# A change to a kernel

A Trainium2 kernel in raw Bass. Each change is traced through the code before it is run; then its result is given, and at the end why.

## The inputs

From the reference program:

~~~python
D_MODEL = 1024
BATCH = 1
SEQ = 512
DEPTH = 1
D_MIX = D_MODEL
SB_HEADS = 8
SB_HEAD_DIM = 64
SB_WIDTH = SB_HEADS * SB_HEAD_DIM
RW_HEADS = 8
RW_HEAD_DIM = 64
RW_WIDTH = RW_HEADS * RW_HEAD_DIM
LORA_W = 64
LORA_A = 64
LORA_G = 128
RW_IN = 3 * RW_WIDTH + LORA_W + LORA_A + LORA_G
SB_IN = 3 * SB_WIDTH
N_IN = SB_IN + RW_IN
Q_BLOCK = 128
N_GROUPS = 4
EXPERTS_PER_GROUP = 8
N_EXPERTS = N_GROUPS * EXPERTS_PER_GROUP
TOP_K_IN_GROUP = 2
D_EXPERT = 256
RMS_EPS = 1e-6
GN_EPS = 64e-5
HEAD_DIM = 64
A_Q_HEADS = 8
A_KV_HEADS = 2
A_WINDOW = 128
B_GROUPS = ((128, 1), (512, 4), (2048, 16))
B_HEADS_PER_GROUP = 8
A_WIDTH = A_Q_HEADS * HEAD_DIM
B_WIDTH = B_HEADS_PER_GROUP * HEAD_DIM
N_BRANCHES = 2
N_BUCKETS = 32
MAX_DISTANCE = 1024
REL_HEADS = A_Q_HEADS + len(B_GROUPS) * B_HEADS_PER_GROUP
IN_WIDTH = sum(PROJ_SIZES)
EPS = 1e-6
NEG_INF = -1e30
_drawn_inputs = setup_inputs
def setup_inputs(seed=0):
    out = dict(first_inputs(seed))
    for name, value in second_inputs(seed + 1).items():
        if name != "x":
            out[name + "_2"] = value
    return out
def setup_inputs(seed=0):
    import zlib
    import numpy as np
    out = dict(_drawn_inputs(seed))
    spreads = {}
    factors = {'sb_out_g': 3.172,
     'rw_w2': 4.104,
     'rw_a0': 3.041,
     'rw_k_k': 3.72,
     'rw_k_a': 4.116,
     'rw_ln_w': 3.579,
     'rw_ln_b': 4.055,
     'router_grp_b': 6.473,
     'router_exp_b': 5.078,
     'final_norm_g': 2.838,
     'norm_gain_2': 8.0,
     'q_norm_a_2': 8.0,
     'k_norm_a_2': 8.0,
     'q_norm_b_2': 8.0,
     'k_norm_b_2': 8.0,
     'sink_a_2': 8.0,
     'b_merge_2': 8.0}
    for name, (base, spread) in spreads.items():
        noise = np.random.default_rng([zlib.crc32(name.encode()), seed]).standard_normal(out[name].shape)
        drawn = base * np.exp(spread * noise) if base else spread * noise
        out[name] = jnp.asarray(drawn.astype(out[name].dtype))
    for name, factor in factors.items():
        out[name] = (out[name] * factor).astype(out[name].dtype)
    return out
~~~

## The kernel

This version passes the check below. Parts that the changes do not touch are left out, as marked.

~~~python
from contextlib import ExitStack
import numpy as np
import concourse.bass as bass
from concourse import mybir
F32 = mybir.dt.float32
F32R = mybir.dt.float32r
I32 = mybir.dt.int32
ALU = mybir.AluOpType
ACT = mybir.ActivationFunctionType
AX_X = mybir.AxisListType.X
P = 128
S = 512
# ... lines 13 to 18 left out
FT = HW // P
# ... lines 20 to 27 left out
CH = 64
NC = S // CH
LEVELS = 6
# ... lines 31 to 33 left out
DE = 256
# ... lines 35 to 67 left out
    def sem(self, name):
        self.own.append(self.nc.alloc_semaphore(name))
        return self.own[-1]
# ... lines 71 to 76 left out
def make_masks(pool, made, const):
# ... lines 78 to 95 left out
    for l in range(LEVELS):
        m = 1 << l
        lv = wide[:, l, :]
# ... lines 99 to 107 left out
        step(pool.tensor_copy(const["level"][b:b + CH, :, :], wide[b:b + CH, :, b:b + CH]))
        step(pool.tensor_copy(const["chunk_causal"][b:b + CH, :, :], cm[b:b + CH, :, b:b + CH]))
        step(pool.tensor_copy(const["eye"][b:b + CH, :], const["ident"][b:b + CH, b:b + CH]))
class Setup:
    def __init__(self, s, A, const, bank):
        self.A, self.const, self.bank = A, const, bank
# ... lines 114 to 129 left out
        const, ident = self.const, self.const["ident"]
# ... lines 131 to 153 left out
        const, par = self.const, self.const["par"]
# ... lines 155 to 162 left out
class Features:
    def __init__(self, s, tag, src, scale, gain, dst, const, banks, diag):
        self.src, self.scale, self.gain, self.dst, self.const, self.banks = src, scale, gain, dst, const, banks
# ... lines 166 to 185 left out
    def low(self, dve, k):
        dve.wait_ge(self.high_st, k + 1)
        dve.scalar_tensor_tensor(out=self.dst[1][:, k, :], in0=self.banks[k % len(self.banks)][:, :], scalar=self.gain_col(k),
                                 in1=self.dst[0][:, k, :], op0=ALU.mult, op1=ALU.subtract).then_inc(self.low_st, 1)
UNIT = 256
# ... lines 191 to 194 left out
class EarlyFeatures:
    def __init__(self, s, A, const, um, tmp, banks, H, made):
        self.made = made
        self.A, self.const, self.um, self.tmp, self.banks, self.H = A, const, um, tmp, banks, H
# ... lines 199 to 210 left out
    def make_starts(self, pool):
        pool.memset(self.starts[:, :], 1.0).then_inc(self.started, 1)
        pool.wait_ge(self.started, 1)
        pool.memset(self.starts[:, 0:S:CH], 0.0).then_inc(self.started, 1)
# ... lines 215 to 342 left out
            def _(sp):
                sp.wait_ge(setup.padded, 1)
                setup.load(sp, 0, 8)
                wts.load(sp, 0)
                setup.load(sp, 8, len(PARAM_ROWS))
                wts.load(sp, 1)
                for i in range(2, NU):
                    wts.load(sp, i)
                    if i == 3:
                        early.load(sp)
# ... lines 353 to 400 left out
            def _(pool):
                setup.make(pool)
                make_masks(pool, masks_made, const)
                early.make_starts(pool)
# ... lines 405 to 500 left out
class SplitWeights:
# ... lines 502 to 506 left out
        self.tag, self.part = tag, None
# ... lines 508 to 512 left out
        self.part = [[p[:, i] for i in range(2)] for p in both]
# ... lines 514 to 520 left out
    def split_high(self, act, n):
# ... lines 522 to 529 left out
        act.activation(self.part[0][n % 2], self.slot(n), ACT.Copy).then_inc(self.high, 1)
    def split_low(self, dve, n):
# ... lines 532 to 536 left out
        dve.tensor_tensor(self.part[1][n % 2], self.slot(n), self.part[0][n % 2],
                          ALU.subtract).then_inc(self.low, 1)
# ... lines 539 to 544 left out
def stick_breaking(nc, const, qk, v, raw, um, R, H):
# ... lines 546 to 548 left out
    with Scope(nc) as s:
# ... lines 550 to 578 left out
        with nc.Block() as block:
            @block.tensor
            def _(pe):
# ... lines 582 to 620 left out
                for f in range(FT):
                    if f >= 2:
                        pe.wait_ge(bonus_st, f - 1)
                    pe.matmul(avt[f % 2][:, :], const["heads"][:, :], R["bonus"][:, f, :], start=True, stop=True).then_inc(bz, 1)
# ... lines 625 to 639 left out
            def _(dve):
                def softplus(h):
                    dve.wait_ge(l_ready, h + 1)
                    if h >= 2:
                        dve.wait_ge(suf_ready, 3 * (h - 1))
                    dve.scalar_tensor_tensor(out=spl[:, h % 2, :], in0=zt[h % 2][:, 0:N], scalar=0.0, in1=ln[:, h % 2, :],
                                             op0=ALU.max, op1=ALU.add).then_inc(sp_ready, 1)
                def mask(h):
                    z, neg = zt[h % 2], const["neg_causal"][:, :]
                    last = z[:, S:S + 2 * 3 * P].rearrange("p (a n) -> p a n", a=2)[:, :, 0:P]
                    for n, (d, m) in enumerate(((z[:, 2 * S:2 * S + P], neg), (last, twice(neg)), (z[:, 0:P], neg))):
                        dve.wait_ge(suf_ready, 3 * h + n + 1)
                        dve.tensor_tensor(d, d, m, ALU.add).then_inc(neg_ready, 1)
                dve.tensor_tensor(R["bh"][:, :, :], R["bh"][:, :, :], H["cum"], ALU.mult).then_inc(steps, 1)
                for f in range(FT):
                    dve.wait_ge(bz, f + 1)
                    dve.tensor_tensor(R["bonus"][:, f, :], avt[f % 2][:, :], vT[:, f, :], ALU.mult).then_inc(bonus_st, 1)
                mid = R["mid"].rearrange("p (f c) -> p f c", c=NC)
                dve.tensor_tensor(R["step"], mid[:, :, 0:NC - 1], mid[:, :, 1:NC], ALU.mult).then_inc(steps, 1)
                softplus(0)
                for h in range(NH):
                    mask(h)
                    if h + 1 < NH:
                        softplus(h + 1)
                norm.scale(dve, 0)
                norm.scale(dve, 1)
            @block.gpsimd
            def _(pool):
                for h in range(NH):
                    pool.wait_ge(sp_ready, h + 1)
                    sp, a = spl[:, h % 2, :], acc[:, h % 2, :]
                    for d in diagonals(sp):
                        pool.tensor_tensor(d, d, twice(const["causal"][:, 0, :]), ALU.mult).then_inc(masked, 1)
                    pool.wait_ge(masked, 2 * (h + 1))
                    pool.tensor_tensor(a[:, 0:P], blk(sp, 2, 3), blk(sp, 3), ALU.add).then_inc(summed, 1)
                    pool.tensor_tensor(a[:, P:2 * P], blk(sp, 1, 2, 3), blk(sp, 2, 2, 3), ALU.add).then_inc(summed, 1)
                    pool.wait_ge(summed, 3 * h + 1)
                    pool.tensor_tensor(a[:, 2 * P:3 * P], blk(sp, 1, 3), a[:, 0:P], ALU.add).then_inc(summed, 1)
# ... lines 678 to 718 left out
        self.const, self.x, self.first = const, x, tiles[0]
# ... lines 720 to 739 left out
        dve.scalar_tensor_tensor(out=self.x[:, f, :], in0=self.x[:, f, :], scalar=par_col(self.const, PARAM_AT["sb_out_g"] + f),
                                 in1=self.rs[:, i, :], op0=ALU.mult, op1=ALU.mult).then_inc(self.scaled, 1)
def rwkv_chunks(nc, A, const, um, R, scratch, heads):
    G = 2 * TT
    vT = um[:, 2 * FT:3 * FT, :]
    with Scope(nc) as s:
# ... lines 746 to 753 stand in the diff
        sc_bank = l_bank
        kk_st = s.sem("kk_tokens_stored")
        tok_ready, tok_st = s.sem("tokens_turned"), s.sem("tokens_stored")
        sc_ready, sc_st = s.sem("scores_ready"), s.sem("scores_stored")
        bv_ready, bv_st = s.sem("bv_ready"), s.sem("bv_stored")
        u_ready, u_st = s.sems("u_ready", 2), s.sems("u_stored", 2)
        xu_ready, ux_ready = s.sems("xu_ready", 2), s.sems("ux_ready", 2)
        x_st, xt_st = s.sems("x_stored", 2), s.sems("xt_stored", 2)
        gh_ready, gh_st = s.sem("gh_ready"), s.sem("gh_stored")
        qo_ready, mn_ready = s.sem("q_o_ready"), s.sem("m_n_ready")
        q_st, o_st, m_st, n_st = s.sem("q_stored"), s.sem("o_stored"), s.sem("m_stored"), s.sem("n_stored")
        norm = HeadNorm(s, const, heads, (2, 3))
# ... lines 766 to 771 stand in the diff
            return row.rearrange("p (c h t) -> p c h t", h=2, t=CH)[:, :, h, :]
        with nc.Block() as block:
            @block.sync
            def _(sp):
                sp.dma_start(R["g2"], A["rw_g2"][0]).then_inc(g2_in, 16)
                sp.wait_ge(g2_in, 16)
            @block.tensor
            def _(pe):
                def scores(f):
# ... lines 781 to 784 left out
                    for r in range(2):
                        if f % 2:
                            pe.wait_ge(sc_st, 4 * (f - 1) + 2 * r + 2)
                        for p in (2 * r, 2 * r + 1):
                            for j, src in enumerate((R["bh"], R["kh"])):
                                for h, hs in halves:
                                    for odd in range(2):
                                        at = (p % 2) * 4 * CH + j * 2 * CH
                                        m = pe.matmul(sc_bank[r][odd][hs, at:at + 2 * CH], src[head(odd), f, p * P + h * CH:p * P + (h + 1) * CH],
                                                      R["kr"][head(odd), :, TT * f + p, hs], start=True, stop=True)
                        m.then_inc(sc_ready, 1)
                def turn_tokens(f):
                    for p in range(TT):
# ... lines 798 to 804 left out
                        for j, src in enumerate((R["kr"][:, 0, i, :], vT[:, f, ps], R["bh"][:, f, ps], R["kh"][:, f, ps])):
                            m = pe.transpose(f_bank[p % 2][:, j * P:(j + 1) * P], src, ident)
                        m.then_inc(tok_ready, 1)
                def key_values(f):
# ... lines 809 to 814 left out
                    if f >= 2:
                        pe.wait_ge(bv_st, f - 1)
                        pe.wait_ge(m_st, 2 * (f - q))
                        pe.wait_ge(n_st, f - q)
                    for g in range(G):
                        for h, hs in halves:
# ... lines 821 to 847 stand in the diff
                    pe.wait_ge(xt_st[q], LEVELS * (f // 2 + 1))
                    pe.wait_ge(bv_st, f + 1)
                    for r in range(2):
                        for g in range(4 * r, 4 * r + 4):
                            for h, hs in halves:
                                m = pe.matmul(bank[r][hs, (g % 4) * P:(g % 4 + 1) * P], xt[hs, q, g, :], tok[hs, q, g // 2, KK:BV + 1, head(g)],
                                              start=True, stop=True)
                        m.then_inc(gh_ready, 1)
                def outputs(f):
                    q = f % 2
                    bank = f_bank if q else l_bank[0]
                    pe.wait_ge(gh_st, 2 * f + 2)
                    for g in range(G):
                        p, at = g // 2, (g // 2) * 2 * CH
                        for h, hs in halves:
                            qo = bank[h][head(g), at:at + 2 * CH]
                            pe.matmul(qo[:, 0:CH], gh[hs, q, g, 0, :], sc[hs, q, g, 1, :], start=True, stop=True)
                            pe.matmul(qo[:, CH:2 * CH], gh[hs, q, g, 1, :], sc[hs, q, g, 1, :], start=True, stop=False)
                            m = pe.matmul(qo[:, CH:2 * CH], tok[hs, q, p, V, head(g)], sc[hs, q, g, 3, :], start=False, stop=True)
                    m.then_inc(qo_ready, 1)
                def states(f):
# ... lines 869 to 872 left out
                    for g in range(G):
                        p, at = g // 2, (g // 2) * 2 * HD
                        for h, hs in halves:
                            mn = s_bank[h][head(g), at:at + 2 * HD]
                            pe.matmul(mn[:, 0:HD], gh[hs, q, g, 0, :], tok[hs, q, p, B, head(g)], start=True, stop=True)
                            pe.matmul(mn[:, HD:2 * HD], tok[hs, q, p, B, head(g)], gh[hs, q, g, 1, :], start=True, stop=False)
                            m = pe.matmul(mn[:, HD:2 * HD], tok[hs, q, p, K, head(g)], tok[hs, q, p, V, head(g)], start=False, stop=True)
# ... lines 880 to 886 left out
                for i in range(FT // 2):
# ... lines 888 to 894 left out
                    states(f)
                    outputs(f + 1)
                    if more:
                        scores(f + 2)
                    states(f + 1)
                    if more:
# ... lines 901 to 906 stand in the diff
                    for p in range(TT):
                        i = TT * f + p
                        act.wait_ge(tok_ready, i + 1)
                        if f >= 2:
                            act.wait_ge(mn_ready, f - 1)
                        bank = f_bank[p % 2][:, :].rearrange("p (j n) -> p j n", j=4)
# ... lines 913 to 917 left out
                def store_corrections(f):
                    bank = l_bank[1] if f % 2 else f_bank
                    for r in range(2):
                        act.wait_ge(gh_ready, 2 * f + r + 1)
                        act.activation(gh[:, f % 2, 4 * r:4 * r + 4, :, :].rearrange("p g k n -> p (g k n)"), bank[r][:, :], ACT.Copy,
                                       scale=-1.0).then_inc(gh_st, 1)
                def store_outputs(f):
                    bank = f_bank if f % 2 else l_bank[0]
                    for h, hs in halves:
                        act.wait_ge(q_st, 2 * f + h + 1)
                        act.activation(by_half(R["o"][:, f, :], h), bank[h][:, :].rearrange("p (c k t) -> p c k t", c=TT, k=2)[:, :, 1, :],
                                       ACT.Copy).then_inc(o_st, 1)
                def store_states(f):
                    for h, hs in halves:
                        act.wait_ge(m_st, 2 * f + h + 1)
                        for p in range(TT):
                            c, at = 2 * p + h, p * 2 * HD + HD
                            ins = act.activation(R["mn"][:, NC * f + c, 1, :], s_bank[h][:, at:at + HD], ACT.Copy,
                                                 scale=R["step"][:, f, c:c + 1] if c < NC - 1 else 1.0)
# ... lines 937 to 958 left out
            def _(dve):
                def mask_scores(f):
                    mask = const["chunk_causal"][:, :, :].rearrange("p k t -> p (k t)").unsqueeze(1).to_broadcast([P, 2, 4 * CH])
                    for r in range(2):
                        dve.wait_ge(sc_ready, 2 * f + r + 1)
                        if f >= 2:
                            dve.wait_ge(mn_ready, f - 1)
                        for odd in range(2):
                            g = 4 * r + odd
                            dve.tensor_tensor(sc[:, f % 2, g:g + 3:2, :, :].rearrange("p g k t -> p g (k t)"),
                                              sc_bank[r][odd][:, :].rearrange("p (g x) -> p g x", g=2), mask, ALU.mult).then_inc(sc_st, 1)
# ... lines 970 to 993 stand in the diff
                    for h, hs in halves:
                        dve.tensor_tensor(by_half(R["q"][:, f, :], h), bank[h][:, :].rearrange("p (c k t) -> p c k t", c=TT, k=2)[:, :, 0, :],
                                          R["kr"][:, 1, TT * f:TT * (f + 1), hs], ALU.add).then_inc(q_st, 1)
                def finish_states(f):
                    dve.wait_ge(mn_ready, f + 1)
                    for h, hs in halves:
                        dve.tensor_tensor(R["mn"][:, NC * f + h:NC * (f + 1):2, 0, :],
                                          s_bank[h][:, :].rearrange("p (c k n) -> p c k n", c=TT, k=2)[:, :, 0, :],
                                          eye[:, :].unsqueeze(1).to_broadcast([P, TT, HD]), ALU.add).then_inc(m_st, 1)
# ... lines 1003 to 1017 left out
def rwkv_output(nc, const, um, R, mixT, next_w):
    with Scope(nc) as s:
# ... lines 1020 to 1033 left out
        mn = R["mn"][:, :, :, :].rearrange("p (f c) k n -> p f c k n", c=NC)
        def state(c, f):
            return mn[:, f, 0, 1, :] if c == 1 else st[:, c, f, :]
        with nc.Block() as block:
            @block.sync
            def _(sp):
                for n in range(2):
                    next_w.load(sp, n)
            @block.tensor
            def _(pe):
                for c in range(1, NC - 1):
                    for f in range(FT):
                        if c > 1:
                            pe.wait_ge(zs, FT * (c - 2) + f + 1)
                        for b in (0, HD):
                            m = pe.matmul(z_bank[f][b:b + HD, 0:HD], R["mn"][b:b + HD, f * NC + c, 0, :],
                                          state(c, f)[b:b + HD, :], start=True, stop=True)
                        m.then_inc(step_ready, 1)
                    if c <= FT:
                        if c > 2:
                            pe.wait_ge(gate_st, c - 2)
                        pe.matmul(g_bank[(c - 1) % 2][:, :], R["g2"][:, (c - 1) * P:c * P], um[:, 3 * FT + 1, :],
                                  start=True, stop=True).then_inc(gate_ready, 1)
                pe.wait_ge(zs, FT * (NC - 2))
                for j in range(FT + 2):
                    if j < FT:
                        if j >= 2:
                            pe.wait_ge(o_st, j - 1)
                        for c in range(1, NC):
                            for b in (0, HD):
                                m = pe.matmul(o_bank[j % 2][b:b + HD, c * CH:(c + 1) * CH], state(c, j)[b:b + HD, :],
                                              R["q"][b:b + HD, j, c * CH:(c + 1) * CH], start=True, stop=True)
                        m.then_inc(o_ready, 1)
                    if 0 <= j - 1 < FT:
# ... lines 1068 to 1071 left out
                        pe.matmul(m_bank[i % 2][:, :], const["heads"][:, :], R["o"][:, i, :], start=True, stop=True).then_inc(mean, 1)
# ... lines 1073 to 1079 left out
            def _(dve):
                for c in range(1, NC - 1):
                    for f in range(FT):
                        dve.wait_ge(step_ready, FT * (c - 1) + f + 1)
                        dve.scalar_tensor_tensor(out=state(c + 1, f), in0=z_bank[f][:, 0:HD], scalar=R["step"][:, f, c:c + 1],
                                                 in1=mn[:, f, c, 1, :], op0=ALU.mult, op1=ALU.add).then_inc(zs, 1)
                w, bcol = PARAM_AT["rw_ln_w"], PARAM_AT["rw_ln_b"]
                for j in range(FT + 2):
                    if j < FT:
                        dve.wait_ge(o_ready, j + 1)
                        o = R["o"][:, j, CH:S]
                        dve.tensor_tensor(o, o_bank[j % 2][:, CH:S], o, ALU.add).then_inc(o_st, 1)
                    if 0 <= j - 1 < FT:
# ... lines 1093 to 1097 left out
                        dve.scalar_tensor_tensor(out=xc[:, i % 2, :], in0=m_bank[i % 2][:, :], scalar=-1.0 / HD,
                                                 in1=R["o"][:, i, :], op0=ALU.mult, op1=ALU.add).then_inc(cent, 1)
                    if 0 <= j - 2 < FT:
# ... lines 1101 to 1107 left out
                        dve.scalar_tensor_tensor(out=y, in0=y, scalar=par_col(const, bcol + i), in1=R["bonus"][:, i, :],
# ... lines 1109 to 1111 left out
                        dve.tensor_tensor(mixT[:, FT + i, :], y, R["gate"][:, i, :], ALU.mult).then_inc(fin, 1)
            @block.scalar
            def _(act):
                act.preload_act_table_set("natural_log_exp_and_others")
                for f in range(FT):
                    act.wait_ge(gate_ready, f + 1)
                    act.activation(R["gate"][:, f, :], g_bank[f % 2][:, :], ACT.Copy).then_inc(gate_st, 1)
                for i in range(FT):
                    act.wait_ge(cent, i + 1)
                    if i >= 2:
                        act.wait_ge(var, i - 1)
                    act.activation(sq[:, i % 2, :], xc[:, i % 2, :], ACT.Square).then_inc(sqd, 1)
                    act.wait_ge(var, i + 1)
                    if i >= 2:
                        act.wait_ge(fin, 3 * (i - 2) + 1)
                    act.activation(rs[:, i % 2, :], v_bank[i % 2][:, :], ACT.Ln, scale=1.0 / HD, bias=const["gn_eps"][:, :]).then_inc(lg, 1)
                    act.wait_ge(lg, i + 1)
                    act.activation(rs[:, i % 2, :], rs[:, i % 2, :], ACT.Exp, scale=-0.5).then_inc(rstd, 1)
def out_projection(nc, const, wts, xT, h, tag, out=None, early=None):
    NU = len(wts.cols)
    with Scope(nc) as s:
# ... lines 1133 to 1143 left out
        with nc.Block() as block:
# ... lines 1145 to 1204 left out
            def _(act):
                for k in range(KC):
                    act.activation(x[0][k], xT[:, k, :], ACT.Copy).then_inc(x_high, 1)
                    if k == 0:
                        wts.split_high(act, 0)
                wts.split_high(act, 1)
                if head:
                    act.preload_act_table(ACT.Sqrt)
                for u in range(NU):
                    wts.split_high(act, u + 2)
                    if head:
                        for k in (2 * u, 2 * u + 1):
                            head.store(act, k)
                        head.square(act, u, added)
                if head:
                    head.scale(act)
            @block.gpsimd
            def _(pool):
                if head:
                    head.constants(pool)
                    pool.wait_ge(x_low, KC)
                    head.lists.first_gather(pool)
            @block.vector
            def _(dve):
                for k in range(KC):
                    dve.wait_ge(x_high, k + 1)
                    dve.tensor_tensor(x[1][k], xT[:, k, :], x[0][k], ALU.subtract).then_inc(x_low, 1)
                    if k == 0:
                        wts.split_low(dve, 0)
                for u in range(NU):
                    wts.split_low(dve, u + 1)
                    for c in range(TT):
                        dve.wait_ge(ready, TT * u + c + 1)
                        dst = h[:, c, u * UNIT:(u + 1) * UNIT]
                        dve.tensor_tensor(dst, banks[(TT * u + c) % nb][:, 0:UNIT], dst, ALU.add).then_inc(added, 1)
                if head:
                    head.finish(dve)
                    head.choose(dve)
class Router:
    MADE = 8
    def __init__(self, s, A, M, const, h, room, spare):
        self.A, self.M, self.const, self.h = A, M, const, h
# ... lines 1247 to 1254 left out
        self.part = s.sb("ffn_ss_part", [P, TT, D // UNIT])
# ... lines 1256 to 1269 left out
        self.t_bank, self.l_bank = s.ps("router_in_ps"), s.ps("logit_ps")
# ... lines 1271 to 1304 left out
    def score(self, pe, k):
# ... lines 1306 to 1308 left out
        pe.matmul(self.l_bank[0:NL, :], self.w[:, k, :], self.hT[:, k % 2, :], start=(k == 0), stop=(k == KC - 1)).then_inc(self.scored, 1)
    def square(self, act, u, added):
        for c in range(TT):
# ... lines 1312 to 1315 left out
            act.activation(self.sq[:, :], self.h[:, c, u * UNIT:(u + 1) * UNIT], ACT.Square, accum_out=self.part[:, c, u:u + 1]).then_inc(self.squared, 1)
# ... lines 1317 to 1346 left out
    def finish(self, dve):
        rs, lg, rstd = self.rs, self.lg, self.rstd
        dve.wait_ge(self.squared, TT * (D // UNIT))
        dve.tensor_reduce(self.ss[:, :], self.part[:, :, :], AX_X, ALU.add).then_inc(rstd, 1)
# ... lines 1351 to 1355 left out
        dve.tensor_copy(self.lt, self.l_bank[0:NL, :]).then_inc(self.lt_st, 1)
        dve.wait_ge(rstd, 4)
        dve.wait_ge(self.back, 1)
        dve.tensor_tensor(lg[:, :, :], self.t_bank[:, 0:TT * NL].rearrange("p (c n) -> p c n", c=TT),
                          rs[:, :].unsqueeze(2).to_broadcast([P, TT, NL]), ALU.mult).then_inc(self.lg_st, 1)
        dve.wait_ge(self.lg_st, 1)
        dve.tensor_tensor(lg[:, :, :], lg[:, :, :], self.b[:, :].unsqueeze(1).to_broadcast([P, TT, NL]), ALU.add).then_inc(self.lg_st, 1)
        dve.wait_ge(self.lg_st, 2)
    def choose(self, dve):
# ... lines 1365 to 1390 left out
        dve.tensor_tensor(self.t4[:, :, :], lg[:, :, 0:NG], wide(self.gm[:, :], NG), ALU.subtract).then_inc(self.less, 1)
        dve.tensor_tensor(M["second_exp"][:, :], top[1][:, :], top[0][:, :], ALU.subtract).then_inc(self.less, 1)
# ... lines 1393 to 1406 left out
class Lists:
    def __init__(self, s, M):
# ... lines 1409 to 1414 left out
        self.zeroed, self.offs_made, self.x_in = s.sem("gathered_zeroed"), s.sem("offsets_made"), s.sems("tokens_gathered", GB)
    def mark(self, dve, n, at):
        pl = self.M["places"][:, :, :].rearrange("p j c -> p (j c)")
        dve.tensor_tensor(at, pl.unsqueeze(2).to_broadcast([P, 2 * TT, CAP]),
                          self.M["place_row"][:, :].unsqueeze(1).to_broadcast([P, 2 * TT, CAP]), ALU.is_equal).then_inc(self.marked, 1)
# ... lines 1420 to 1439 left out
    def first_gather(self, pool):
        pool.iota(self.offs[:, :, :], [[S, 2], [0, NE]], base=S, channel_multiplier=0, allow_small_or_imprecise_dtypes=True).then_inc(self.offs_made, 1)
        for j in range(GB):
            pool.memset(self.xg[j][:, :], 0.0).then_inc(self.zeroed, 1)
        pool.wait_ge(self.zeroed, GB)
# ... lines 1445 to 1454 left out
def experts(nc, A, const, h, xn_dram, y_dram, M):
    with Scope(nc) as s:
# ... lines 1457 to 1492 left out
        with nc.Block() as block:
            @block.sync
            def _(sp):
                last = rounds(sp)
                with sp.Fori(0, last) as rnd:
                    for e in range(NE - NB + 1):
                        if e < NE - NB:
                            sp.wait_ge(gu, rnd * NE + e + 1)
                            load_matrix(sp, A, M, "gate", e % NB, e + NB)
                            load_matrix(sp, A, M, "up", e % NB, e + NB)
                        if e:
                            sp.wait_ge(y_r, rnd * NE + e)
                            load_matrix(sp, A, M, "down", (e - 1) % NB, e - 1 + NB)
                    sp.wait_ge(y_r, rnd * NE + NE)
                    sp.sem_inc(seen_sp)
                    with sp.If(rnd + 1 < last):
                        for j in range(NB):
                            load_expert(sp, A, M, j, j)
                sp.dma_start(M["second_w"], second_columns(A)[0][:, :, second_columns(A)[1][0]:second_columns(A)[1][0] + UNIT]).then_inc(const["second_w_in"], 16)
                sp.dma_start(fin_g, A["final_norm_g"].rearrange("(a d) -> a d", a=1).broadcast_to([P, D])).then_inc(gain_in, 16)
                sp.wait_ge(places_free, last + 1)
                for c in range(TT):
                    sp.dma_start(yg[c], rows[:, c, :, :]).then_inc(got[c], 16)
# ... lines 1516 to 1627 left out
            def _(dve):
# ... lines 1629 to 1635 left out
                def store_tokens(rnd, e):
                    dve.wait_ge(turned, rnd * NE + e + 1)
                    dve.tensor_tensor(xT[e % 2][:, :, :], t_bank[e % 2][:, :].rearrange("p (k c) -> p k c", k=KC),
                                      M["gain"][:, :].unsqueeze(2).to_broadcast([P, KC, CAP]), ALU.mult).then_inc(t_st, 1)
# ... lines 1640 to 1699 left out
BUCKETS = 32
SKEW = 16
COL = {"qa": 0, "ka": 512, "va": 640, "qb": 768, "kb": 2304, "vb": 3840, "ga": 5376, "gb": 5888, "mg": 6400}
class BiasRows:
    def __init__(self, s, A, const, room, bank):
        self.A, self.const, self.bank = A, const, bank
# ... lines 1706 to 1750 left out
def project_second(nc, A, const, hT, T, wts):
# ... lines 1752 to 1754 left out
    for u in range(len(wts.cols)):
# ... lines 1756 to 1766 left out
        else:
            g, half = divmod((col - COL["vb"]) // UNIT, 2)
# ... lines 1769 to 1777 left out
    with Scope(nc) as s:
        sq, rs = (T["scratch"][:, i * 2 * S:(i + 1) * 2 * S].rearrange("p (b t) -> p b t", b=2) for i in range(2))
        sq_part = [s.sb(f"qk_sq_{n}", [P, b, S], F32R) for n, b in (("high", 2), ("low", 1))]
        bank = [s.ps(f"proj_ps{i}") for i in range(NBANK)]
# ... lines 1782 to 1790 left out
        with nc.Block() as block:
            @block.sync
            def _(sp):
                rows = T["v_dram"].rearrange("(c p) w -> p c w", p=P)
                early = 2 * HW // UNIT
                bias.load(sp)
                for u in range(1, len(wts.cols)):
                    wts.load(sp, u)
                    if u == 2:
                        bias.store(sp)
                    if 3 <= u < early + 3:
                        cols = slice((u - 3) * UNIT, (u - 2) * UNIT)
                        sp.wait_ge(v_st, plain.index(last_job[u - 3]) + 1)
                        sp.dma_start(rows[:, :, cols], T["v12"][:, :, cols]).then_inc(T["v12_written"], 16)
                    if u == early + 4:
                        sp.wait_ge(T["v12_written"], 16 * early)
                        sp.wait_ge(bias.stored, 64)
                        load_bias(sp, const, T["band0"], 0, 0, 3 * P, T["band0_in"])
                sp.wait_ge(v_st, len(plain))
                for half in range(2):
                    to, frm = slice(half * CH, (half + 1) * CH), slice((1 - half) * CH, (2 - half) * CH)
                    sp.dma_start(T["v0"][to, 0, :], T["v0_plain"][to, half * (TT - 1), :]).then_inc(T["v0_in"], 16)
                    sp.dma_start(T["v0"][to, 1:TT, :], T["v0_plain"][frm, half:half + TT - 1, :]).then_inc(T["v0_in"], 16)
# ... lines 1814 to 1896 left out
            def _(pool):
                for i in range(len(normed)):
                    pool.wait_ge(sq_high, i + 1)
                    if i:
                        pool.wait_ge(summed, i)
                    pool.tensor_tensor(sq_part[1][:, 0, :], sq[:, i % 2, :], sq_part[0][:, i % 2, :], ALU.subtract).then_inc(sq_low, 1)
# ... lines 1903 to 1935 left out
def windowed_attention(nc, const, T, next_w):
# ... lines 1937 to 1940 left out
    with Scope(nc) as s:
# ... lines 1942 to 1975 left out
        def part(g, i, q, h, what):
# ... lines 1977 to 1980 left out
        with nc.Block() as block:
            @block.sync
            def _(sp):
                load_bias(sp, const, T["band1"], 1, CH, 2 * P, tiled[0])
                for k in range(2):
                    load_bias(sp, const, T["classes"][:, :, k * P:(k + 1) * P], 2 + k, 0, P, tiled[1 + k])
                sp.wait_ge(biased, HU * units.index((1, 0, 0)))
                sp.dma_start(T["v12"][:, :, :], T["v_dram"].rearrange("(t c) w -> t c w", c=CLS)).then_inc(v12_in, 16)
                sp.wait_ge(used, HU * units.index((2, 0, 0)))
                next_w.load(sp, 0)
                for c in range(CLS):
                    sp.wait_ge(o_st, units.index((2, c, 1)) + 1)
                    sp.dma_start(T["part_dram"].rearrange("(t c) w -> c t w", c=CLS)[c], T["y12"][:, c, :]).then_inc(class_out, 16)
                sp.wait_ge(class_out, 16 * CLS)
            @block.vector
            def _(dve):
# ... lines 1997 to 2000 left out
                def bias(u, h):
# ... lines 2002 to 2019 left out
                    dve.tensor_tensor_reduce(out=sc[:, u % 2, h, 0:w], in0=s_bank[n % 4][:, 0:w], in1=tile, scale=-1.0,
                                             scalar=nsink[:, head:head + 1] if g == 0 else -3.0 * NEG, op0=ALU.add, op1=ALU.min,
                                             accum_out=part(g, i, q, h, 0)).then_inc(biased, 1)
# ... lines 2023 to 2025 left out
                def finish(u):
# ... lines 2027 to 2030 left out
                    if g == 0:
# ... lines 2032 to 2034 left out
                        dve.tensor_tensor(T["ya"][:, i, HU * HD * q:HU * HD * (q + 1)].rearrange("p (h d) -> p h d", h=HU),
                                          o.rearrange("p (h d) -> p h d", h=HU),
                                          inv[:, u % 2, :].unsqueeze(2).to_broadcast([P, HU, HD]), ALU.mult).then_inc(o_st, 1)
# ... lines 2038 to 2125 left out
            def _(act):
                act.preload_act_table_set("natural_log_exp_and_others")
                for u in range(NU):
                    g, i, q = units[u]
                    w = width(u)
                    for h in range(HU):
                        act.wait_ge(biased, HU * u + h + 1)
                        act.activation(sc[:, u % 2, h, 0:w], sc[:, u % 2, h, 0:w], ACT.Exp, scale=-1.0, bias=part(g, i, q, h, 0),
                                       accum_out=part(g, i, q, h, 1)).then_inc(p_ready, 1)
                    if 2 <= u < 2 + TT:
                        act.activation(const["h"][:, u - 2, :], const["h"][:, u - 2, :], ACT.Copy, scale=const["fin_rstd"][:, u - 2:u - 1])
                    if g == 0:
                        act.wait_ge(less, u + 1)
                        act.activation(ex[:, u, :], ex[:, u, :], ACT.Exp).then_inc(sunk, 1)
# ... lines 2140 to 2189 left out
def gate_and_merge(nc, A, const, hT, T, merged, wts, next_w):
# ... lines 2191 to 2194 left out
    with Scope(nc) as s:
# ... lines 2196 to 2205 left out
        bank = [s.ps(f"gate_ps{i}") for i in range(NBANK)]
# ... lines 2207 to 2210 left out
        turned, t_st, ready, sig_r, gated, part = (
            s.sem("gm_" + n) for n in ("turned", "branch_gated", "ready", "sigmoid", "gate_ready", "part"))
        y = [T["ya"], T["y0"]]
        with nc.Block() as block:
            @block.sync
            def _(sp):
                for n in range(NU):
                    if n:
                        wts.load(sp, n)
                    if n == 0:
                        groups.load(sp)
                    if n >= NU - 2:
                        sp.wait_ge(turned, 2 * FT)
                        next_w.load(sp, n - (NU - 2))
                    if n < 2:
                        sp.dma_start(bw[n][:, :, :], (wa, wb)[n]).then_inc(b_in, 16)
            @block.tensor
            def _(pe):
# ... lines 2229 to 2249 left out
                for j in range(4):
                    for half in range(2):
                        for b in range(2):
# ... lines 2253 to 2258 left out
                            else:
                                k, r = divmod(o - 2 * NGU, 4)
                                pe.wait_ge(sig_r, 2 * NGU + 2 * k + r + 1) if r < 2 else pe.wait_ge(part, 3 * k + r - 1)
# ... lines 2262 to 2266 left out
                        for b in range(2):
# ... lines 2268 to 2270 left out
                            else:
                                k, r = divmod(o - 2 * NGU, 4)
                                pe.wait_ge(sig_r, 2 * NGU + 2 * k + r + 1) if r < 2 else pe.wait_ge(part, 3 * k + r - 1)
# ... lines 2274 to 2280 left out
            def _(act):
                wts.split_high(act, 0)
                for f in range(2 * NGU):
                    if f % 2 == 0:
                        wts.split_high(act, f // 2 + 1)
                    if f == 2 * NGU - 2:
                        groups.exps(act)
                    act.wait_ge(ready, f + 1)
                    if f >= 3:
                        act.wait_ge(gated, f - 2)
                    act.activation(sg[:, f % 3, :], bank[f % NBANK][:, :], ACT.Sigmoid).then_inc(sig_r, 1)
                wts.split_high(act, NGU + 1)
                for t in range(KC):
                    for b in range(2):
                        i = 2 * NGU + 2 * t + b
                        n = 2 * NGU + 4 * t + b
                        act.wait_ge(ready, n + 1)
                        o = i - 3
                        if o < 2 * NGU:
                            act.wait_ge(gated, o + 1)
                        else:
                            k, r = divmod(o - 2 * NGU, 2)
                            act.wait_ge(part, 3 * k + r + 1)
                        act.activation(sg[:, i % 3, :], bank[n % NBANK][:, :], ACT.Sigmoid,
                                       bias=par_col(const, PARAM_AT["b_merge_2"] + b * KC + t)).then_inc(sig_r, 1)
                        if t % 2:
                            wts.split_high(act, NGU + t + 1 + b)
            @block.vector
            def _(dve):
# ... lines 2310 to 2322 left out
                for t in range(KC):
# ... lines 2324 to 2326 left out
                    for b in range(2):
# ... lines 2328 to 2331 left out
                        if b == 0 and t:
                            dve.wait_ge(part, 3 * t)
                        dve.tensor_tensor(mix[:, b, :], bank[n % NBANK][:, :], sg[:, i % 3, :], ALU.mult).then_inc(part, 1)
                    dve.wait_ge(part, 3 * t + 2)
                    dve.tensor_tensor(merged[:, t, :], mix[:, 0, :], mix[:, 1, :], ALU.add).then_inc(part, 1)
# ... lines 2337 to 2374 left out
def program(nc, A, out):
    Scope.ended = []
    with Scope(nc) as g:
        const = {"h": g.sb("h", [P, TT, D]), "ident": g.sb("ident", [P, P]), "par": g.sb("params", [P, N_PARAMS]),
                 "heads": g.sb("heads", [P, P]), "heads_exact": g.sb("heads_exact", [P, P], F32R),
                 "head_gains": g.sb("head_gains", [P, 4]), "sink": g.sb("sink", [P, NH]),
                 "bias_dram": nc.dram_tensor("bias_rows_dram", (4, NH, SKEW, 512), F32, kind="Internal").ap(),
                 "factors": g.sb("token_factors", [P, 2, TT]),
                 "second_w_in": g.sem("second_w_loaded"),
# ... lines 2384 to 2390 left out
        M = {"gate": [], "up": [], "down": [], "places": once.sb("places", [P, 2, TT]), "marks": once.sb("place_marks", [P, 2 * TT, 2, NE]),
             "place_row": once.sb("place_row", [P, CAP]), "gain": once.sb("ffn_gain", [P, KC]),
             "group_exp": once.sb("group_exp", [P, TT, NG]), "second_exp": once.sb("second_exp", [P, TT]),
             "weights": once.sb("route_weights", [P, 2, TT]), "rounds": once.sb("rounds", [P, 1], I32),
             "xn_dram": nc.dram_tensor("ffn_in_dram", (S, D), F32, kind="Internal").ap(),
             "xn_in": g.sem("ffn_in_stored"), "gain_in": g.sem("ffn_gain_loaded"), "exps": g.sem("route_exps")}
        y_dram = nc.dram_tensor("expert_rows_dram", (2 * S, D), F32, kind="Internal").ap()
        keys = g.sb_right("slot_scratch_and_keys", [P, 3 * KC * DE])
        part = [keys[:, i * KC * DE:(i + 1) * KC * DE] for i in range(3)]
        M["second_w"] = part[0].rearrange("p (k n) -> p k n", k=KC)
        with Scope(nc) as moe:
# ... lines 2402 to 2412 left out
            with Scope(nc) as b1:
# ... lines 2414 to 2416 left out
                scratch = keys[:, 0:2 * KC * DE]
                raw = scratch.rearrange("p (a k n) -> p a k n", a=2, k=KC)
                with Scope(nc) as mid:
                    const.update({"level": mid.sb("level", [P, LEVELS, CH]),
                                  "chunk_causal": mid.sb("chunk_causal", [P, 4, CH]), "eye": mid.sb("eye", [P, CH])})
# ... lines 2422 to 2425 left out
                    R = {"gate": part[2].rearrange("p (f t) -> p f t", f=FT), "bonus": um[:, 0:FT, :], "kr": kr, "bh": b_hat,
# ... lines 2427 to 2445 left out
                            solve = ch.sb("chunk_solve", [P, 2 * KC * DE])
# ... lines 2447 to 2462 left out
def shape_constants():
    def bucket(rel):
        half, exact = BUCKETS // 2, BUCKETS // 4
# ... lines 2466 to 2490 left out
~~~

## The check

Each version is built for the chip and then run in the instruction-level simulator with its race detector on. The run must end, and the outputs must be finite and agree with the reference within bounds. A version can fail by a data race, a semaphore race, a deadlock, NaN or inf, wrong values, a read of memory that it has not written, or a refusal by the build. The simulator fills memory that was never written with NaN and refuses most reads of bytes that still belong to an earlier tile.

## Change 1, to the kernel above

~~~diff
--- before.py
+++ after.py
@@ -746,8 +746,10 @@
         tok = s.sb("token_side", [P, 2, TT, 5, P])
         KK, BV, V, B, K = range(5)
         sc = s.sb("chunk_scores", [P, 2, G, 4, CH])
-        xt, x, u = (scratch[:, i * 2 * G * CH:(i + 1) * 2 * G * CH].rearrange("p (q g t) -> p q g t", q=2, g=G) for i in range(3))
-        gh = scratch[:, 4 * G * CH:8 * G * CH].rearrange("p (q g k n) -> p q g k n", q=2, g=G, k=2)
+        xt, x, u0, u1 = (scratch[:, i * 2 * G * CH:(i + 1) * 2 * G * CH].rearrange("p (q g t) -> p q g t", q=2, g=G) for i in range(4))
+        u = (u0, u1)
+        gh = R["gate"].rearrange("p f t -> p (f t)").rearrange("p (q g k n) -> p q g k n", q=2, g=G, k=2)
+        zeroed = s.sem("solver_columns_zeroed")
         s_bank = [s.ps(f"score_ps{i}") for i in range(2)]
         l_bank = [[s.ps(f"level_ps{q}{i}") for i in range(2)] for q in range(2)]
         f_bank = [s.ps(f"final_ps{i}") for i in range(2)]
@@ -766,6 +768,16 @@
         g2_in = s.sem("lora_g_loaded")
         ident, eye = const["ident"][:, :], const["eye"]
         halves = ((0, slice(0, CH)), (1, slice(CH, P)))
+        def half(t, l, h):
+            return t.rearrange("p (b h x) -> p b h x", h=2, x=1 << l)[:, :, h, :]
+        def halves_of(t, l, h):
+            return t.rearrange("p g (b h x) -> p g b h x", h=2, x=1 << l)[:, :, :, h, :]
+        def packed(bank, l):
+            return bank[:, 0:G * CH // 2].rearrange("p (g b x) -> p g b x", g=G, x=1 << l)
+        def stale(t, old, new):
+            if new > old:
+                return t.rearrange("p q g (a n b o c) -> p (q g a) n b o c", n=2, b=1 << new - old - 1, o=2, c=1 << old)[:, :, 1, :, 0, :]
+            return t.rearrange("p q g (a o b n c) -> p (q g a) o b n c", o=2, b=1 << old - new - 1, n=2, c=1 << new)[:, :, 0, :, 1, :]
         def head(g):
             return slice(HD * (g % 2), HD * (g % 2 + 1))
         def by_half(row, h):
@@ -821,27 +833,33 @@
                             m = pe.matmul(s_bank[q][hs, g * HD:(g + 1) * HD], sc[hs, q, g, 2, :], tok[hs, q, g // 2, V, head(g)],
                                           start=True, stop=True)
                     m.then_inc(bv_ready, 1)
-                def products(out, lhs, rhs):
+                def products(out, lhs, rhs, w=CH // 2):
                     for g in range(G):
                         for h, hs in halves:
-                            m = pe.matmul(out[hs, g * CH:(g + 1) * CH], lhs(hs, g), rhs(hs, g), start=True, stop=True)
+                            m = pe.matmul(out[hs, g * w:(g + 1) * w], lhs(hs, g), rhs(hs, g), start=True, stop=True)
                     return m
                 def levels(i):
                     pe.wait_ge(sc_st, 8 * (i + 1))
                     for l in range(LEVELS):
+                        n = LEVELS * i + l
                         for q in range(2):
                             if l:
                                 pe.wait_ge(x_st[q], (LEVELS - 1) * i + l)
                             products(l_bank[q][0], lambda hs, g: sc[hs, q, g, 0, :],
-                                     lambda hs, g: x[hs, q, g, :] if l else eye[hs, :]).then_inc(u_ready[q], 1)
+                                     lambda hs, g: half(x[hs, q, g, :] if l else eye[hs, :], l, 0)).then_inc(u_ready[q], 1)
+                        pe.wait_ge(zeroed, n + 1)
                         for q in range(2):
-                            pe.wait_ge(u_st[q], LEVELS * i + l + 1)
+                            pe.wait_ge(u_st[q], n + 1)
                             if l:
-                                pe.wait_ge(xt_st[q], LEVELS * i + l)
+                                pe.wait_ge(xt_st[q], n)
                             if 0 < l < LEVELS - 1:
-                                products(l_bank[q][0], lambda hs, g: xt[hs, q, g, :], lambda hs, g: u[hs, q, g, :]).then_inc(xu_ready[q], 1)
-                            products(l_bank[q][1], lambda hs, g: u[hs, q, g, :],
-                                     lambda hs, g: xt[hs, q, g, :] if l else eye[hs, :]).then_inc(ux_ready[q], 1)
+                                products(l_bank[q][0], lambda hs, g: xt[hs, q, g, :],
+                                         lambda hs, g: half(u[l % 2][hs, q, g, :], l, 0)).then_inc(xu_ready[q], 1)
+                            if l:
+                                products(l_bank[q][1], lambda hs, g: u[l % 2][hs, q, g, :],
+                                         lambda hs, g: half(xt[hs, q, g, :], l, 1)).then_inc(ux_ready[q], 1)
+                            else:
+                                products(l_bank[q][1], lambda hs, g: u[0][hs, q, g, :], lambda hs, g: eye[hs, :], CH).then_inc(ux_ready[q], 1)
                 def corrections(f):
                     q = f % 2
                     bank = l_bank[1] if q else f_bank
@@ -901,6 +919,15 @@
                         scores(f + 3)
                         turn_tokens(f + 2)
                         turn_tokens(f + 3)
+            @block.gpsimd
+            def _(pool):
+                for p in range(2):
+                    pool.memset(u[p], 0.0).then_inc(zeroed, 1)
+                for n in range(2, LEVELS * (FT // 2)):
+                    old, new = (n - 2) % LEVELS, n % LEVELS
+                    for q in range(2):
+                        pool.wait_ge(ux_ready[q], n - 1)
+                    pool.memset(stale(u[new % 2], old, new), 0.0).then_inc(zeroed, 1)
             @block.scalar
             def _(act):
                 def store_tokens(f):
@@ -970,24 +997,34 @@
                 def solve(i):
                     ids = eye[:, :].unsqueeze(1).to_broadcast([P, G, CH])
                     for l in range(LEVELS):
-                        lv = const["level"][:, l, :].unsqueeze(1).to_broadcast([P, G, CH])
+                        n = LEVELS * i + l
+                        size = [P, G, CH >> l + 1, 1 << l]
+                        lv = half(const["level"][:, l, :], l, 0).unsqueeze(1).to_broadcast(size)
+                        if n < 2:
+                            dve.wait_ge(zeroed, n + 1)
                         for q in range(2):
-                            dve.wait_ge(u_ready[q], LEVELS * i + l + 1)
-                            if l:
-                                dve.wait_ge(ux_ready[q], LEVELS * i + l)
-                            elif i:
+                            dve.wait_ge(u_ready[q], n + 1)
+                            if n >= 2:
+                                dve.wait_ge(ux_ready[q], n - 1)
+                            if l == 0 and i:
                                 dve.wait_ge(mn_ready, 2 * i)
-                            dve.tensor_tensor(u[:, q, :, :], l_bank[q][0][:, :].rearrange("p (g t) -> p g t", g=G), lv, ALU.mult).then_inc(u_st[q], 1)
+                            dve.tensor_tensor(halves_of(u[l % 2][:, q, :, :], l, 0), packed(l_bank[q][0], l), lv, ALU.mult).then_inc(u_st[q], 1)
                         for q in range(2):
-                            bank = [l_bank[q][j][:, :].rearrange("p (g t) -> p g t", g=G) for j in range(2)]
                             if l == 0:
-                                dve.wait_ge(u_st[q], LEVELS * i + 1)
-                                dve.tensor_tensor(x[:, q, :, :], ids, u[:, q, :, :], ALU.subtract).then_inc(x_st[q], 1)
+                                dve.wait_ge(u_st[q], n + 1)
+                                dve.wait_ge(zeroed, n + 1)
+                                dve.tensor_tensor(x[:, q, :, :], ids, u[0][:, q, :, :], ALU.subtract).then_inc(x_st[q], 1)
                             elif l < LEVELS - 1:
                                 dve.wait_ge(xu_ready[q], (LEVELS - 2) * i + l)
-                                dve.tensor_tensor(x[:, q, :, :], x[:, q, :, :], bank[0], ALU.subtract).then_inc(x_st[q], 1)
-                            dve.wait_ge(ux_ready[q], LEVELS * i + l + 1)
-                            dve.tensor_tensor(xt[:, q, :, :], xt[:, q, :, :] if l else ids, bank[1], ALU.subtract).then_inc(xt_st[q], 1)
+                                part = halves_of(x[:, q, :, :], l, 0)
+                                dve.tensor_tensor(part, part, packed(l_bank[q][0], l), ALU.subtract).then_inc(x_st[q], 1)
+                            dve.wait_ge(ux_ready[q], n + 1)
+                            if l:
+                                part = halves_of(xt[:, q, :, :], l, 1)
+                                dve.tensor_tensor(part, part, packed(l_bank[q][1], l), ALU.subtract).then_inc(xt_st[q], 1)
+                            else:
+                                dve.tensor_tensor(xt[:, q, :, :], ids, l_bank[q][1][:, :].rearrange("p (g t) -> p g t", g=G),
+                                                  ALU.subtract).then_inc(xt_st[q], 1)
                 def finish_outputs(f):
                     bank = f_bank if f % 2 else l_bank[0]
                     dve.wait_ge(qo_ready, f + 1)
~~~

### Trace

1. The diff, in order.
 - Hunk 1: `scratch` is cut into `xt, x, u0, u1`, `gh` moves to `R["gate"]`, and semaphore `zeroed` is new.
 - Hunk 2: adds the view helpers `half`, `halves_of`, `packed` and `stale`.
 - Hunk 3 (PE): products take half the columns (w = 32) in `l_bank[q][0/1]`, `u[l % 2]` alternates, and `pe.wait_ge(zeroed, n + 1)` is added.
 - Hunk 4 (Pool): a new queue of memsets on `u`, gated by `ux_ready`.
 - Hunk 5 (DVE): `solve` writes halves of `u`, `x`, `xt`; the `ux_ready` wait falls back one level; `zeroed` waits are added.

2. Space. TT = 4, so G = 8 and 2·G·CH = 1024. Four views span 0..4096. The old `gh` ended at 8·G·CH = 4096, so the scratch is long enough. The new `gh` needs 2·8·2·64 = 2048 columns, and `R["gate"]` is `part[2]`, KC·DE = 2048 columns. The printed writer of `gate` is `rwkv_output`, a later block. Whether a left-out line keeps something else in `part[2]` cannot be settled from the printed lines.

3. Is the half-column arithmetic right? `u = level * (sc.T @ x)`. Scores have the source token on partitions and the later token on columns, so the transpose is lower triangular: nonzero rows have bit l = 1 and nonzero columns bit l = 0. Half 0 is therefore the right set for `u` and for `xt.T @ u`. `u.T @ xt` lands in columns with bit l = 1, and `half(xt, l, 1)` with `halves_of(xt, l, 1)` agree. At l = 0, w = CH gives 512 columns of `l_bank[q][1]`; later levels fill 256 and `packed` reads 0:256. At l = 5, size is [P, 8, 1, 32]. The masks themselves are made in left-out lines, but the algebra is consistent with their former use.

4. Operand forms. A matmul's rhs becomes [64, b, x] against a flat output; `corrections` already has a 3-D rhs against a flat output. DVE operands have three free dimensions g, b, x, and the Trainium skill's DVE page on scalar operands and state names three 3-D patterns for this layout, with the SBUF page taking partitions separately. Pool touches only SBUF here. Nothing is refused by these rules.

5. Does `stale` clear the right columns? For n = 2, old = 0 and new = 2: c = 1, b = 2, a = 8; it selects bit 2 = 1, bit 0 = 0. For n = 6, old = 4 and new = 0: c = 1, b = 8, a = 1; it selects bit 4 = 0, bit 0 = 1. For n = 11, old = 3 and new = 5: c = 8, b = 2, a = 1. After each clear plus the write of bit new = 0 columns, the other columns are zero. The induction starts from the two full memsets. Values hold when the order holds.

6. Can the waits lock up? PE at n needs `zeroed >= n + 1`. Pool's memset n needs both `ux_ready >= n - 1`, which come from iteration n - 2. DVE at n needs the same. n = 2 needs 1, n = 6 needs 5, n = 11 needs 10. All are earlier PE work, so there is no cycle. `zeroed` has one incrementing queue, ending at 12, so its thresholds are unambiguous.

7. DVE's write of `u[n % 2]` against PE's reads at n - 2: `dve.wait_ge(ux_ready[q], n - 1)` follows the `ux` products, and `xu` stands before `ux` on PE, whose matmuls complete in program order. Closed. DVE's write at n and Pool's memset at n touch complementary columns (bit new = 0 against 1). Closed. For n = 0 and 1 the `zeroed` wait precedes the first write.

8. PSUM reuse. The `u` product at level l waits `x_st[q] >= 5i + l`, so the previous `packed(l_bank[q][0])` read is done. `ux` waits `xt_st[q] >= n` for l > 0. `xu` writes after `u_st[q]`. These close inside a pair.

9. Pool's memset against every reader of the old `u`. Readers at n - 2 are PE, covered by `ux_ready`, and at l = 0 also DVE: `dve.tensor_tensor(x[:, q, :, :], ids, u[0][:, q, :, :], ALU.subtract).then_inc(x_st[q], 1)`. Does `ux_ready >= 1` imply that this read ended? On PE the l = 0 `ux` products wait `zeroed >= 1` and `u_st[q] >= 1`; the `if l:` wait on `xt_st` is skipped, and no wait on `x_st` comes before them. PE's first `x_st` wait is at l = 1, after both `ux_ready` increments. So the increments do not depend on the DVE subtraction.

10. Hand run, i = 0. DVE writes u0 for q = 0, then q = 1; `u_st[0] = u_st[1] = 1`. PE issues `ux` for q = 0, then q = 1, reaching `ux_ready[0] = ux_ready[1] = 1`. Pool, at n = 2, passes both waits and runs `pool.memset(stale(u[0], 0, 2), 0.0)` over both q. DVE meanwhile does x for q = 0, waits `ux_ready[0] >= 1`, does xt for q = 0, and only then reads `u[0][:, 1]`. Nothing holds Pool until that read ends. The read covers all 64 columns, including 4, 6, 12, 14 and so on, which the memset zeroes.

11. Could another wait give the order? DVE's `zeroed >= n + 1` at n = 0 asks for 1, the first full memset, and orders nothing against the third. Pool waits on no `x_st`, `xt_st` or `u_ready`. The architecture page of the Trainium skill says engines run independently and meet only through semaphores. The gap repeats at i = 1: n = 8 waits `ux_ready >= 7`, iteration 6, again l = 0. For other levels DVE reads no `u`, so only n = 2 and n = 8 are exposed.

12. Weighing. Layout, algebra, clears and thresholds hold on the printed lines. The unordered pair in steps 9 to 11 exists whatever the schedule, since no semaphore path joins DVE's x read of `u[0]` to Pool's memset. An early memset would also spoil `x`, but a race detector should meet the unordered access first. The forecast is a data race between Pool and DVE on `u0`.

Verdict before the run: it fails with a data race (chance of passing: 6 in 100).

### Result

The version failed with a data race.

~~~text
RaceCondition: Single-core race (core 0)
WRITE(chunk_solve) without proper synchronization with prior op READ(chunk_solve) which is DVE instruction #128, but this WRITE is only synchronized with DVE instructions through #127.
Prior Instruction I-3999 : DVE TensorTensor wait:S[solver_columns_zeroed]>=1 out=[dt.float32@chunk_solve_set+1024:[[4096, 128], [1, 512]]] in=[dt.float32@eye_set:[[64, 128], [0, 8], [1, 64]], dt.float32@chunk_solve_set+2048:[[4096, 128], [1, 512]]] op=AluOpType.subtract  update:S[x_stored0]++1
Current Instruction I-3802 :  PL Memset wait:S[ux_ready1]>=1 out=[dt.float32@chunk_solve_set+2052:[[4096, 128], [8, 128], [2, 2]]] mode=Const constant=0  update:S[solver_columns_zeroed]++1
~~~

## Trying a fix

Steps 9 to 11 found it: the prior read I-3999 (DVE, `x_stored0`) is the subtraction on `u0`; Pool's I-3802, start 2052, is memset n = 2. Memsets 2 and 8 need `x_st` for both q, at counts 1 and 6.

~~~diff
--- before.py
+++ after.py
@@ -928,4 +928,6 @@
                     for q in range(2):
                         pool.wait_ge(ux_ready[q], n - 1)
+                        if old == 0:
+                            pool.wait_ge(x_st[q], (LEVELS - 1) * (n // LEVELS) + 1)
                     pool.memset(stale(u[new % 2], old, new), 0.0).then_inc(zeroed, 1)
             @block.scalar
~~~

`x_st[q]` rises on the subtraction itself, five times per pair, so counts 1 and 6 mark both reads. Those subtractions need only `zeroed` 1 and 7, from memsets 0 and 6, so Pool cannot block itself. Later `x_st` increments follow PE's wait on the same counts. Other accesses to `u` are joined through PE. What remains is the move of `gh` into `R["gate"]`, whose neighbours are left out, and values not yet compared. Chance of passing: 87 in 100.

The patched version passed the check.

The run passes with memsets 2 and 8 held behind the subtractions. It cures the race; n = 8 was not tested alone, and nothing ran on a chip. Those memsets lose their overlap with these reads. By the code (not run), a wait on `x_st[q]` before each q's own l = 0 `ux` products would also order them. Waiting for both q before the first of them would deadlock, since DVE subtracts for q = 1 only after its wait on `ux_ready[0]`. "Other accesses to `u` are joined through PE" is too wide: DVE's writes at n = 0 and 1 wait on `zeroed` directly, and from n = 2 on DVE's write and Pool's memset of the same n are not ordered at all but touch complementary columns (step 7).

## Why change 1 failed

By the Trainium skill's architecture page, engines meet only through semaphores and unsynced access to the same memory is a real hazard. Bytes may be cleared only after each engine's last read of their old contents. In the printed lines before the change Pool did not write `u`, and DVE's next write of `u` waited on `u_ready[q]`, which PE raised only after its own wait on `x_st[q]`. Early zeros would corrupt `x` on a chip (not run).

The trace in hindsight. The forecast was right, by the real cause. Step 9 decided it. Step 10 dwelt on q = 1, while the message names the q = 0 read; both lacked order.

Step 5 is false in one number: for n = 6 it says "c = 1, b = 8, a = 1". Since o·b·n·c = 2·8·2·1 = 32, a is 2; the selected bits are unaffected.

The n = 8 race of step 11 follows from the code, but no run showed it, since the first run stopped at n = 2. Step 2's doubt about `part[2]` and step 3's layout of masks and scores rested on left-out lines. The pass of the patched version settles both for the simulator only.

To carry over. When an engine clears or overwrites a buffer for reuse, list every engine that reads the old contents and check that each read is ordered before the clear, by a wait or a chain of waits, or, for the clearing engine's own reads, also by an explicit drain. Here a semaphore from PE's products said nothing about DVE's own read of `u[0]`, which happens only at level 0.
